# A change to a kernel

A Trainium2 kernel in raw Bass. Each change is traced through the code before it is run; then its result is given, and at the end why.

## The inputs

From the reference program:

~~~python
D_MODEL = 1024
BATCH = 1
SEQ = 1024
DEPTH = 1
DA_HEADS = 4
DA_HEAD_DIM = 64
DA_V_DIM = 2 * DA_HEAD_DIM
DA_QK_WIDTH = DA_HEADS * 2 * DA_HEAD_DIM
DA_WIDTH = DA_HEADS * DA_V_DIM
Q_BLOCK = 128
HB_HEADS = 4
HB_HEAD_DIM = 64
HB_WIDTH = HB_HEADS * HB_HEAD_DIM
MAX_NEG_LOGIT = 80.0
GC_HEADS = 4
GC_KEY_DIM = 32
GC_VAL_DIM = 64
GC_KEY_WIDTH = GC_HEADS * GC_KEY_DIM
GC_WIDTH = GC_HEADS * GC_VAL_DIM
GC_GATE_RANK = 16
GC_GATE_NORMALIZER = 16.0
CHUNK = 64
N_BRANCH = 3
D_FF = 4 * D_MODEL
N_MOD = 6
EPS = 1e-6
IN_SIZES = (DA_QK_WIDTH, DA_QK_WIDTH, DA_WIDTH,
            HB_WIDTH, HB_WIDTH, HB_WIDTH, HB_WIDTH, HB_WIDTH,
            GC_KEY_WIDTH, GC_KEY_WIDTH, GC_WIDTH, GC_WIDTH,
            GC_GATE_RANK, GC_GATE_RANK,
            N_BRANCH * D_MODEL)
D_IN = (2 * DA_QK_WIDTH + DA_WIDTH + 5 * HB_WIDTH + 2 * GC_KEY_WIDTH + 2 * GC_WIDTH
        + 2 * GC_GATE_RANK + N_BRANCH * D_MODEL)
DEPTH_2 = 2
HEAD_DIM = 64
ROPE_THETA = 500000.0
GRID_W = 64
def setup_inputs(seed=0):
    out = dict(first_inputs(seed))
    for name, value in second_inputs(seed + 1).items():
        if name != "x":
            out[name + "_2"] = value
    return out
def setup_inputs(seed=0):
    import zlib
    import numpy as np
    out = dict(_drawn_inputs(seed))
    spreads = {}
    factors = {'diff_subln_g': 4.325,
     'hgrn_norm_g': 4.165,
     'gla_gate_b': 4.848,
     'gla_norm_g': 4.706,
     'norm_mix_2': 2.85,
     'even_gmlp_norm_2': 4.384,
     'even_b_spatial_2': 4.292,
     'odd_cq_norm_2': 8.0,
     'odd_ckv_norm_2': 8.0,
     'odd_dq_norm_2': 8.0,
     'odd_dk_norm_2': 8.0,
     'final_norm_2': 2.837}
    for name, (base, spread) in spreads.items():
        noise = np.random.default_rng([zlib.crc32(name.encode()), seed]).standard_normal(out[name].shape)
        drawn = base * np.exp(spread * noise) if base else spread * noise
        out[name] = __import__('jax').numpy.asarray(drawn.astype(out[name].dtype))
    for name, factor in factors.items():
        out[name] = (out[name] * factor).astype(out[name].dtype)
    return out
~~~

## The kernel

This version passes the check below. Parts that the changes do not touch are left out, as marked.

~~~python
import concourse.bass as bass
from concourse import mybir
from concourse.alu_op_type import AluOpType as ALU
from contextlib import ExitStack
import numpy as np
F32 = mybir.dt.float32
F32R = mybir.dt.float32r
U32 = mybir.dt.uint32
U8 = mybir.dt.uint8
ACT = mybir.ActivationFunctionType
AX = mybir.AxisListType
P = 128
S = 1024
D = 1024
NT = S // P
KD = D // P
HALF = 512
EPS = 1e-6
SLOT = KD * HALF
RING = 4
MLA_W, MLA_AT = 8 * 320, 10
LOWEST = -3.0e38
EVEN_W = KD * 3 * P
class Stage:
    def __init__(self, nc, name):
        self.nc, self.name, self.ctx, self.sems = nc, name, ExitStack(), []
    def __enter__(self):
        return self
    def __exit__(self, *exc):
        self.ctx.__exit__(*exc)
        self.nc.clear_and_free_semaphores(self.sems)
        self.nc.all_engine_barrier()
    def sb(self, name, shape, dt=F32):
        return self.ctx.enter_context(self.nc.sbuf_tensor(f"{self.name}_{name}", shape, dt))
    def ps(self, name, shape):
        return self.ctx.enter_context(self.nc.psum_tensor(f"{self.name}_{name}", shape, F32))
    def sem(self, name):
        self.sems.append(self.nc.alloc_semaphore(f"{self.name}_{name}"))
        return self.sems[-1]
    def block(self):
        return self.ctx.enter_context(self.nc.Block())
class Steps:
    def __init__(self, eng, sem):
        self.eng, self.sem, self.n, self.base = eng, sem, 0, 0
# ... lines 45 to 48 left out
    def turn(self, i, per):
        self.start, self.per, self.base = self.n, per, i * per
# ... lines 51 to 56 left out
        self.buf, self.buf_r = twin_buffer(nc, ctx, "ring", [P, RING, SLOT])
# ... lines 58 to 60 left out
        self.limit = self.total
# ... lines 62 to 64 left out
    def take(self, count):
        first, self.used = self.used, self.used + count
        return first
    def slot(self, g, k, n):
        return self.buf[:, g % RING, 0:k * n].rearrange("p (k n) -> p k n", k=k)
    def wait(self, eng, g, i=0, per=0):
# ... lines 71 to 108 left out
        first = m["ring"].take(NCH)
# ... lines 110 to 112 left out
        bias, mod = st.sb("bias", [P, NCH, HALF]), st.sb("mod", [P, NCH, HALF])
        acc = st.sb("acc", [P, 2, HALF])
        h, g = st.sb("h", [P, 2, D]), st.sb("gain", [P, D])
        ss, rs = st.sb("ss", [P, NT]), st.sb("rs", [P, NT])
        out, TP = st.ps("out", [P, 2, HALF]), st.ps("tp", [P, 2, KD, P])
# ... lines 118 to 123 left out
        block = st.block()
        NORMED = {4: (0,), 5: (1, 2), 6: (3,), 7: (4, 5), 8: (6,), 9: (7,)}
        flat = mod[:, :, :].rearrange("p c n -> p (c n)")
        shift, scale = flat[:, 0:D], flat[:, D:2 * D]
# ... lines 128 to 130 left out
        def _(sp):
            for t in range(NT):
                sp.dma_start(x[:, t, :], m["x"][t * P:(t + 1) * P, :]).then_inc(x_in[t], 16)
            m["ring"].feed(sp)
        @block.gpsimd
        def _(pool):
            pool.dma_start(ccol[:], m["c_col"]).then_inc(loaded, 16)
            pool.dma_start(g[:], m["norm_mix_g"]).then_inc(loaded, 16)
            pool.dma_start(m["ident"][:], m["ident_dram"]).then_inc(m["ident_in"], 16)
            pool.memset(bias[:, :, :].rearrange("p c n -> p (c n)"), 0.0).then_inc(zeroed, 1)
            pool.wait_ge(zeroed, 1)
            pool.dma_start(bias[0:1, :, :].rearrange("p c n -> p (c n)"), m["ada_b"][0:1, :]).then_inc(bias_in, 16)
            for c in range(4, NCH, 2):
                pool.wait_ge(added, c + 2)
                pool.dma_start(m["mod"][0:1, c * HALF:(c + 2) * HALF], flat[0:1, c * HALF:(c + 2) * HALF])\
                    .then_inc(stored, 16)
            pool.wait_ge(stored, 16 * (NCH - 4) // 2)
# ... lines 148 to 173 left out
            def take(c):
                dve.wait_ge(summed, c + 1)
                m["ring"].release(dve)
                dve.tensor_copy(mod[:, c, :], out[:, c % 2, :]).then_inc(added, 1)
            def norm(t):
                if t >= 2:
                    dve.wait_ge(turned_up, t - 1)
                step(dve.scalar_tensor_tensor(h[:, t % 2, :], x[:, t, :], rs[:, t:t + 1], g[:], ALU.mult, ALU.mult))
                dve.tensor_tensor(h[:, t % 2, :], h[:, t % 2, :], shift, ALU.add).then_inc(h_ready, 1)
# ... lines 183 to 223 left out
        turned, K2 = out is None, KD // 2
        x, g, junk = st.sb("x", [P, NT, D]), st.sb("gain", [P, D]), st.sb("junk", [P, D])
        ss, rs = st.sb("ss", [P, NT]), st.sb("rs", [P, NT])
        TP = st.ps("tp", [P, 2, KD, P])
# ... lines 228 to 231 left out
        block = st.block()
        @block.sync
        def _(sp):
            for t in range(NT):
                sp.dma_start(x[:, t, :], src[t * P:(t + 1) * P, :]).then_inc(x_in[t], 16)
                if t == 0:
                    sp.dma_start(g[:], gain).then_inc(gain_in, 16)
            m["ring"].feed(sp)
            if out is not None:
                for t in range(NT):
                    sp.wait_ge(h_ready, t + 1)
                    sp.dma_start(out[t * P:(t + 1) * P, :], x[:, t, :]).then_inc(stored, 16)
                sp.wait_ge(stored, 16 * NT)
# ... lines 245 to 274 left out
                    dve.tensor_copy(m["hT"][:, K2:KD, (t - 3) * P:(t - 2) * P], TP[:, (t - 3) % 2, K2:KD, :])\
# ... lines 276 to 278 left out
            def _(pe):
                for t in range(NT):
                    pe.wait_ge(h_ready, t + 1)
                    if t >= 2:
                        pe.wait_ge(act_took, t - 1)
                        pe.wait_ge(dve_took, t - 1)
                    for k in range(KD):
                        ins = pe.transpose(TP[:, t % 2, k, :], x[:, t, k * P:(k + 1) * P], m["ident"][:])
                    ins.then_inc(turned_up, 1)
# ... lines 288 to 305 left out
class Attention:
    def __init__(self, st, units, maps, scale, bias=None):
        self.units, self.maps, self.scale, self.bias = units, maps, scale, bias
        self.n_sc = 2 * maps
        self.S = st.ps("scores", [P, 4, HALF])
        self.TP = st.ps("turned", [P, NT, P])
        self.O = st.ps("outs", [P, 2, HALF])
        self.sc = st.sb("sc", [P, self.n_sc, S])
        self.pT = st.sb("pT", [P, 2, NT, P])
        self.nm = st.sb("nm", [P, self.n_sc])
        self.wait_taker = st.sb("wait_taker", [P, 1])
        self.rs = st.sb("rs", [P, 4 * maps])
        self.ri = st.sb("ri", [P, 4 * maps])
        (self.scored, self.s_free, self.shifted, self.exped, self.mixed, self.turned_p, self.tp_free,
         self.sc_free, self.evacuated, self.pv_done, self.out_done) = (
            st.sem(x) for x in ("scored", "s_free", "shifted", "exped", "mixed", "turned_p", "tp_free",
                                "sc_free", "evacuated", "pv_done", "out_done"))
# ... lines 323 to 334 left out
    def pe(self, pe, i, queries, keys, values, ident):
        U, M = self.units, self.maps
# ... lines 337 to 361 left out
    def act(self, act, i):
        U, M = self.units, self.maps
# ... lines 364 to 385 left out
    def dve_steps(self):
        U, M = self.units, self.maps
        return U * M * (0 if self.bias is not None else 1) + U * (2 if M == 2 else 0) + U
    def dve(self, dve, i, step, out, bias=None, minus_lam=None):
        U, M = self.units, self.maps
# ... lines 391 to 428 left out
def turn_over(pe, psum, src, ident, done, free, tiles=range(KD)):
# ... lines 430 to 435 left out
def take_turned(act, psum, dst, done, free, tiles=range(KD)):
# ... lines 437 to 440 left out
def gemm_stage(nc, m):
    with Stage(nc, "even_gemm") as st:
        NS, WIDE, NB = 6, 3 * P, 2
        N, SIZE, HEADS = NS * NT, KD * WIDE, 2 * NB
# ... lines 445 to 452 left out
        A, TP = st.ps("acc", [P, 4, HALF]), st.ps("tp", [P, 2, HALF])
# ... lines 454 to 462 left out
        block = st.block()
# ... lines 464 to 562 left out
def odd_gemm_stage(nc, m):
    with Stage(nc, "odd_gemm") as st:
        QR, KR, RO = 256, 128, 32
        LOW, WIDE, NB, HEADS, VW = QR + KR + RO, 3 * P + 64, 3, 6, 64
        N = 2 * NT
        first = m["ring"].take(1)
        slots = [(first + j) % RING for j in range(RING)]
        buf, buf_r = m["ring"].buf, m["ring"].buf_r
        widths = (LOW, WIDE, WIDE)
        low = buf[:, slots[3], 0:NT * LOW].rearrange("p (t c) -> p t c", c=LOW)
# ... lines 573 to 586 left out
        A, TP, CT = st.ps("acc", [P, 4, HALF]), st.ps("tp", [P, 2, HALF]), st.ps("ct", [P, 2, HALF])
# ... lines 588 to 605 left out
        block = st.block()
# ... lines 607 to 643 left out
        def _(pe):
            pe.wait_ge(m["ident_in"], 16)
            def tile(g, s_, t):
# ... lines 647 to 652 left out
                toks = slice(t * P, (t + 1) * P)
# ... lines 654 to 688 left out
        def _(act):
            def cast_h(q):
                toks = slice(q * 2 * P, (q + 1) * 2 * P)
# ... lines 692 to 748 left out
        def _(dve):
            step = Steps(dve, stepped)
            def low_h(q):
                toks = slice(q * 2 * P, (q + 1) * 2 * P)
                dve.wait_ge(h_cast, q + 1)
                dve.tensor_tensor(h_low[:, :, toks], m["hT"][:, :, toks], h_high[:, :, toks].bitcast(F32), ALU.subtract)\
# ... lines 755 to 795 left out
            for n in range(N):
# ... lines 797 to 801 left out
                turned = tmp[:, 0:NB, :].rearrange("p a (g c) -> p (a g) c", c=64)
# ... lines 803 to 826 left out
def mla_gemm_stage(nc, m, slot):
    with Stage(nc, "mla_gemm") as st:
        G, W, RO = 4, 96, 32
        N = 2 * NT
# ... lines 831 to 833 left out
        KN, V_AT, NB = G * W, G * W + G * 64, 5
# ... lines 835 to 838 left out
        A, TP = st.ps("acc", [P, 4, HALF]), st.ps("tp", [P, 2, 2 * G, P])
# ... lines 840 to 843 left out
        block = st.block()
# ... lines 845 to 866 left out
        def _(pe):
            for n in range(N + 1):
                if n < N:
# ... lines 870 to 872 left out
                    toks, b = slice(t * P, (t + 1) * P), 2 * (n % 2)
# ... lines 874 to 878 left out
                if n >= 1:
# ... lines 880 to 888 left out
                    pe.transpose(TP[:, i % 2, 4, :], x[:, i % 3, 2 * P:KN], m["ident"][:]).then_inc(xt_done, 1)
        @block.scalar
        def _(act):
            for n in range(N + 1):
# ... lines 893 to 900 left out
                if n >= 1:
# ... lines 902 to 905 left out
                    if i % 2 == 0:
                        act.activation(y_rope[:], TP[0:RO, 0, NB, :], ACT.Copy)
                    act.activation(y[:, i % 2, :, :], TP[:, i % 2, 0:NB, :], ACT.Copy).then_inc(y_in, 1)
        @block.vector
        def _(dve):
            step = Steps(dve, stepped)
            dve.wait_ge(par_in, 32)
            for n in range(N):
                t = n // 2
                dve.wait_ge(x_in, n + 1)
                q = x[:, n % 3, 2 * P:KN].rearrange("p (h c) -> p h c", c=RO)
                c4, s4 = (u[:, t * 16:(t + 1) * 16].unsqueeze(1).to_broadcast([P, G, 16]) for u in (cos, sin))
                tm = [tmp[:, j, :].rearrange("p (h c) -> p h c", c=16) for j in range(4)]
                rope(step, dve, q[:, :, 0:16], q[:, :, 16:32], c4, s4, tm)
# ... lines 920 to 927 stand in the diff
            qk, qk_low, qk_high = m["ring"].buf[:, 0:2, :], m["ring"].buf_r[:, 0:2, :], m["ring"].buf_r[:, 2:4, :]
        else:
            qk, qk_low = twin_buffer(nc, st.ctx, f"{kind}_qk", [P, 2, 2, S])
            qk_high = st.sb("qk_high", [P, 2, 2, S], F32R)
        VW = 64 if kind == "gqa" else P
# ... lines 933 to 939 stand in the diff
        SA = st.ps("scores", [P, 4, HALF])
        TP = st.ps("turned", [P, 2, 4, P])
        OR = st.ps("outs", [P, 2, HALF])
        (table_in, high, low, scored, shifted, exped, t_done, ev_act, ev_dve, inverse, wide, r_done, r_in, pv_done,
         normed) = (
            st.sem(x) for x in ("table_in", "high", "low", "scored", "shifted", "exped", "t_done", "ev_act", "ev_dve",
# ... lines 946 to 952 stand in the diff
        def pair_of(t_, p):
            if not mla:
                return t_[:, p % 2, :, :]
            return t_[:, p % 2, 0:KR.stop if p == 0 else QR.stop]
# ... lines 957 to 972 stand in the diff
                    for hd in range(2):
                        for half in range(2):
                            r = 64 * hd + 32 * half
                            sp.dma_start(qk[r:r + 32, b, QR], m["qkT"][5 * g + 4, 64 * j + 32 * hd:64 * j + 32 * hd + 32, :])\
                              .then_inc(qk_in[b], 16)
                            if p == 0:
                                sp.dma_start(qk[r:r + 32, 0, KR], m["qkT"][10, 0:32, half * HALF:(half + 1) * HALF])\
                                  .then_inc(kr_in, 16)
                else:
                    for what, of in ((0, 16 + 3 * (p // 2) + p % 2), (1, 16 + 3 * (p // 2) + 2)):
                        sp.dma_start(qk[:, b, what, :], m["qkT"][of, :, :]).then_inc(qk_in[b], 16)
                if p >= 2:
                    sp.wait_ge(pv_done, NT * (p - 1))
                c = HALF + 64 * (p // 2) if kind == "gqa" else P * p
                sp.dma_start(v[:, b, :, :], m["v"][:, c:c + VW].rearrange("(t p) c -> p t c", p=P))\
                  .then_inc(v_in[b], 16)
                if p == 1 and not mla:
                    m["ring"].feed(sp)
        @block.tensor
        def _(pe):
            for n in range(-1, N + 1):
                if n + 1 < N:
                    p, qb = divmod(n + 1, NT)
                    b = p % 2
                    if qb == 0:
                        pe.wait_ge(low, p + 1)
                    if n >= 0:
                        pe.wait_ge(shifted, 2 * (n + 1))
                    toks = slice(qb * P, (qb + 1) * P)
# ... lines 1002 to 1006 left out
                    for half in range(2):
                        cols = slice(half * HALF, (half + 1) * HALF)
                        for j, (q_, k_) in enumerate(passes):
                            for hd in range(2):
# ... lines 1011 to 1013 left out
                                if half == 1 and j == 2 and not mla:
                                    ins.then_inc(scored, 1)
# ... lines 1016 to 1024 left out
                def turn(hd):
                    u = 2 * n + hd
                    pe.wait_ge(exped, u + 1)
                    for half in range(2):
                        if u >= 1:
                            pe.wait_ge((ev_act, ev_dve)[half], u)
                        for k in range(4):
                            kb = 4 * half + k
                            ins = pe.transpose(TP[:, half, k, :], sc[:, u % 3, kb * P:(kb + 1) * P], m["ident"][:])
                        ins.then_inc(t_done, 1)
                if 0 <= n < N:
                    turn(0)
                if n >= 1:
# ... lines 1038 to 1045 left out
                    if w % NT == 0:
                        pe.wait_ge(v_in[b], 16 * (w // NT // 2 + 1))
                    pe.wait_ge(ev_act, 2 * w + 2)
                    pe.wait_ge(ev_dve, 2 * w + 2)
# ... lines 1050 to 1054 left out
                    ins.then_inc(pv_done, 1)
# ... lines 1056 to 1058 left out
        def _(act):
            def take(u):
                act.wait_ge(t_done, 2 * u + 1)
                if u >= 3:
                    act.wait_ge(pv_done, (u - 3) // 2 + 1)
                act.activation(pT[:, u % 3, 0:4, :], TP[:, 0, :, :], ACT.Copy).then_inc(ev_act, 1)
            def exp(u):
                act.wait_ge(shifted, u + 1)
                act.activation(sc[:, u % 3, :], sc[:, u % 3, :], ACT.Exp, bias=nm[:, u % 4:u % 4 + 1], scale=-1.0,
                               accum_out=rs[:, u % 8:u % 8 + 1]).then_inc(exped, 1)
            for n in range(-1, N + 1):
                if n == -1 or (n % NT == 5 and n // NT + 1 < PAIRS):
                    p = n // NT + 1
                    act.wait_ge(qk_in[p % 2], 16 * LOADS * (p // 2 + 1))
                    if p >= 2:
                        act.wait_ge(scored, 2 * NT * (p - 1))
                    if mla and p == 0:
                        act.wait_ge(kr_in, 64)
                    act.activation(pair_of(qk_high, p), pair_of(qk, p), ACT.Copy).then_inc(high, 1)
                if 0 <= n < N:
                    take(2 * n)
                if n + 1 < N:
                    exp(2 * n + 2)
                if 0 <= n < N:
                    take(2 * n + 1)
                if 0 <= n < N:
                    c = 2 * (n % 4)
                    act.wait_ge(inverse, n + 1)
                    if n >= 2:
                        act.wait_ge(r_done, n - 1)
                    act.activation(rib[:, n % 2, :].rearrange("p (h c) -> p h c", h=2),
                                   ri[:, c:c + 2].unsqueeze(2).to_broadcast([P, 2, 64]), ACT.Copy).then_inc(wide, 1)
                if n + 1 < N:
                    exp(2 * n + 3)
                if n >= 1 and n % 2 == 0:
                    g = n // 2 - 1
                    act.wait_ge(pv_done, n)
                    if g >= 1:
                        act.wait_ge(normed, g)
# ... lines 1098 to 1117 stand in the diff
                if u >= 3:
                    dve.wait_ge(pv_done, (u - 3) // 2 + 1)
                dve.tensor_copy(pT[:, u % 3, 4:8, :], TP[:, 1, :, :]).then_inc(ev_dve, 1)
            for n in range(-1, N + 1):
                if n == -1 or (n % NT == 6 and n // NT + 1 < PAIRS):
                    p = n // NT + 1
                    dve.wait_ge(high, p + 1)
                    dve.tensor_tensor(pair_of(qk_low, p), pair_of(qk, p), pair_of(qk_high, p).bitcast(F32), ALU.subtract)\
                       .then_inc(low, 1)
                if n + 1 < N:
                    shift(2 * n + 2)
                if 0 <= n < N:
                    take(2 * n)
                if n + 1 < N:
                    shift(2 * n + 3)
                if 0 <= n < N:
                    dve.wait_ge(exped, 2 * n + 2)
                    c = 2 * (n % 4)
                    if n >= 4:
                        dve.wait_ge(wide, n - 3)
                    dve.reciprocal(ri[:, c:c + 2], rs[:, c:c + 2]).then_inc(inverse, 1)
                    take(2 * n + 1)
                if n >= 1 and n % 2 == 0:
                    g = n // 2 - 1
                    p, o = g // 4, (g % 4) * 2 * P
# ... lines 1143 to 1148 stand in the diff
        buf, buf_r = m["ring"].buf, m["ring"].buf_r
        w_high = st.sb("w_high", [P, 2, SLOT], F32R)
        o_high, o_low = st.sb("o_high", [P, KD, S], F32R), m["hT_r"]
        raw = st.sb("raw", [P, KEEP, 3, HALF])
        merged = m["oN"]
        tp = st.ps("tp", [P, 2, KD, P])
        U = st.ps("up", [P, 4, HALF])
        turned, o_cast, o_split, w_cast, w_split, u_done, u_free, sig_done, summed, stepped = (
            st.sem(x) for x in ("turned", "o_cast", "o_split", "w_cast", "w_split", "u_done", "u_free", "sig_done",
                                "summed", "stepped"))
        raw_in = [st.sem(f"raw_in{b}") for b in range(KEEP)]
        block = st.block()
        ROWS = (range(0, 4), range(4, 6), range(6, 8))
        HT, N = NT // 2, 2 * KD
        LATER = {0: (4,), 1: (5,), 2: (6, 7)}
        def unit(g):
            return divmod(g, KD)
        def chunk(t_, ct):
            return t_[:, ct // 4, :].rearrange("p (k n) -> p k n", k=KD)[:, :, (ct % 4) * P:(ct % 4 + 1) * P]
        @block.sync
        def _(sp):
            for g in range(N):
                th, ct = unit(g)
                if g >= KEEP:
                    sp.wait_ge(summed, g - KEEP + 1)
                sp.dma_start(raw[:, g % KEEP, :, :], m["gates"].rearrange("(b c) p s -> p b c s", b=3)
                             [:, :, ct, th * HALF:(th + 1) * HALF]).then_inc(raw_in[g % KEEP], 16)
                if g == KEEP:
                    m["ring"].feed(sp)
        @block.tensor
        def _(pe):
            def turn(t):
                if t >= 2:
                    pe.wait_ge(o_split, t - 1)
                for k in range(KD):
                    ins = pe.transpose(tp[:, t % 2, k, :], m["oN"][:, t, k * P:(k + 1) * P], m["ident"][:])
                ins.then_inc(turned, 1)
# ... lines 1186 to 1207 left out
        def _(act):
            def take(t):
                act.wait_ge(turned, t + 1)
                act.activation(o_high[:, :, t * P:(t + 1) * P], tp[:, t % 2, :, :], ACT.Copy).then_inc(o_cast, 1)
            def cast(ct):
                act.wait_ge(m["up_in"][ct // 4], 16)
                act.activation(chunk(w_high, ct), chunk(buf, ct), ACT.Copy).then_inc(w_cast, 1)
# ... lines 1215 to 1256 left out
def diff_gemm_stage(nc, m):
    with Stage(nc, "diff_gemm") as st:
        NS, N, KEEP = 5, 3 * NT, 3
        buf, buf_r = m["ring"].buf, m["ring"].buf_r
        h_high = buf_r[:, 2:4, :].rearrange("p a n -> p (a n)").rearrange("p (k s) -> p k s", k=KD)
        more, more_r = twin_buffer(nc, st.ctx, "diff_gemm_more", [P, 2, SLOT])
        raw = [t_[:, b, :] for t_ in (buf, more) for b in range(2)]
        low = [t_[:, b, :] for t_ in (buf_r, more_r) for b in range(2)]
# ... lines 1265 to 1267 left out
        A = st.ps("acc", [P, 4, HALF])
# ... lines 1269 to 1273 left out
        block = st.block()
        def high(s_):
# ... lines 1276 to 1344 left out
        def _(dve):
            def low_w(s_):
                dve.wait_ge(w_cast, s_ + 2)
                dve.tensor_tensor(of(low, s_), of(raw, s_), high(s_).bitcast(F32), ALU.subtract).then_inc(w_split, 1)
            for part in range(2):
                dve.wait_ge(w_cast, part + 1)
                dve.tensor_tensor(half_of(of(low, 0), part), half_of(of(raw, 0), part), half_of(high(0), part).bitcast(F32),
                                  ALU.subtract).then_inc(w_split, 1)
            for s_ in range(1, NS):
                low_w(s_)
def diff_stage(nc, m):
    with Stage(nc, "diff") as st:
        H, N = 4, 4 * NT
        qk, qk_low = twin_buffer(nc, st.ctx, "diff_qk", [P, 2, 2, S])
        qk_high = m["ring"].buf_r[:, 2, :].rearrange("p (b a s) -> p b a s", b=2, a=2)
        v = st.sb("v", [P, NT, HALF])
        sc = st.sb("sc", [P, 4, S])
        mixes = m["ring"].buf[:, 3, 0:2 * S].rearrange("p (b s) -> p b s", b=2)
        pT = st.sb("pT", [P, 2, NT, P])
        table = st.sb("table", [P, 2, 1920])
        nm, rs, ri, mix = st.sb("nm", [P, 4]), st.sb("rs", [P, 8]), st.sb("ri", [P, 8]), st.sb("mix", [P, 2])
# ... lines 1366 to 1368 left out
        SA = st.ps("scores", [P, 4, HALF])
        TP = st.ps("turned", [P, 2, 4, P])
        O = st.ps("outs", [P, 2, HALF])
        (par_in, v_in, high, low, scored, shifted, exped, mixed, t_done, ev, pv_done, normed, root_in, root, stepped) = (
            st.sem(x) for x in ("par_in", "v_in", "high", "low", "scored", "shifted", "exped", "mixed", "t_done", "ev",
                                "pv_done", "normed", "root_in", "root", "stepped"))
        qk_in = [st.sem(f"qk_in{b}") for b in range(2)]
        table_in = [st.sem(f"table_in{b}") for b in range(2)]
        block = st.block()
# ... lines 1378 to 1397 left out
        def _(pe):
            for n in range(-1, N + 2):
                if n + 1 < N:
                    h, qb = divmod(n + 1, NT)
# ... lines 1402 to 1406 left out
                    qh, kh = qk_high[:, b, 0, qb * P:(qb + 1) * P], qk_high[:, b, 1, :]
                    ql, kl = qk_low[:, b, 0, qb * P:(qb + 1) * P], qk_low[:, b, 1, :]
# ... lines 1409 to 1439 left out
        def _(act):
            act.wait_ge(root_in, 1)
            act.activation(lam[:, 0:2], lam[:, 0:2], ACT.Exp).then_inc(root, 1)
            def exp(u):
                act.wait_ge(shifted, u + 1)
                act.activation(sc[:, u % 4, :], sc[:, u % 4, :], ACT.Exp, bias=nm[:, u % 4:u % 4 + 1], scale=-1.0,
                               accum_out=rs[:, u % 8:u % 8 + 1]).then_inc(exped, 1)
# ... lines 1447 to 1529 left out
def out_norm_stage(nc, m, name, src, gain, gate=None, scale=None, shift=None, turned=range(KD), keep=None, layer=None, ahead=None, o_turned_in=None,
                   halves=False):
    with Stage(nc, name) as st:
        first = m["ring"].take(2)
        o_turned_in = m["hT"] if o_turned_in is None else o_turned_in
        KEEP, mod = 3, scale is not None
        buf, buf_r = m["ring"].buf, m["ring"].buf_r
# ... lines 1537 to 1541 left out
        sc, sh, gt = h[:, 1, :], st.sb("shift", [P, D]), st.sb("gate", [P, D])
        ss, rs = st.sb("ss", [P, NT]), st.sb("rs", [P, NT])
        TP, Y, TH = st.ps("tp", [P, 2, KD, P]), st.ps("y_ps", [P, 2, HALF]), st.ps("th", [P, KD, P])
# ... lines 1545 to 1555 left out
        block = st.block()
# ... lines 1557 to 1582 left out
        def _(pool):
            for t in range(NT):
                pool.wait_ge(added, 2 * t + 2)
                pool.dma_start(m["x1"][t * P:(t + 1) * P, :], x[:, t % KEEP, :]).then_inc(stored[t % KEEP], 16)
                if keep is not None:
                    pool.wait_ge(h_ready, t + 1)
                    pool.dma_start(keep[t * P:(t + 1) * P, :], h[:, t % 2, :]).then_inc(kept[t % 2], 16)
            if keep is None:
                for b in range(KEEP):
                    pool.wait_ge(stored[b], 16 * len(range(b, NT, KEEP)))
# ... lines 1593 to 1740 left out
        buf, buf_r = m["ring"].buf, m["ring"].buf_r
# ... lines 1742 to 1749 left out
        ss, rs = st.sb("ss", [P, 2, NT]), st.sb("rs", [P, 2, NT])
# ... lines 1751 to 1763 left out
        block = st.block()
        NZ, NY = 2 * F, 2 * NT
        @block.sync
        def _(sp):
            sp.dma_start(x[:], m["x1"].rearrange("(t p) d -> p t d", p=P)).then_inc(x_in, 16)
            sp.dma_start(gt[:], m["mod"][0:1, 5 * D:6 * D].to_broadcast([P, D])).then_inc(x_in, 16)
            with sp.Fori(0, TURNS - 1) as i:
                sp.wait_ge(z_done, i * NZ + NZ)
                mlp_load(m, sp, 0, bass.ds(i * 2 + 2, 1))
                sp.wait_ge(y_done, i * NY + NY)
                mlp_load(m, sp, 1, bass.ds(i * 2 + 3, 1))
            sp.wait_ge(z_done, TURNS * NZ)
            sp.dma_start(g_final, m["final_norm_g"]).then_inc(gains_in, 16)
            sp.dma_start(g_even, m["norm_mix_2_0"]).then_inc(gains_in, 16)
            m["ring"].feed(sp)
        @block.gpsimd
        def _(pool):
            for t in range(NT):
                pool.wait_ge(x1_ready, t + 1)
                pool.dma_start(m["x1"][t * P:(t + 1) * P, :], x[:, t, :]).then_inc(stored, 16)
            pool.wait_ge(stored, 16 * NT)
# ... lines 1785 to 1950 left out
        first = m["ring"].take(1)
        buf, buf_r = m["ring"].buf, m["ring"].buf_r
# ... lines 1953 to 1965 left out
        block = st.block()
        @block.sync
        def _(sp):
            for t, src in ((gn, m["even_gmlp_norm_2"]), (ws, m["w_spatial"]), (bs, m["b_spatial"])):
                sp.dma_start(t[:], src).then_inc(par_in, 16)
            sp.dma_start(buf[:, 1, 0:EVEN_W], m["w_even"][0, :, :]).then_inc(m["even_in"], 16)
            m["ring"].feed(sp)
# ... lines 1973 to 1994 left out
        def _(act):
            m["ring"].wait(act, first)
            for j in range(4):
                act.activation(quarter(w_high, j), quarter(buf[:, slot, :], j), ACT.Copy).then_inc(w_cast, 1)
            for t in range(NT):
                act.wait_ge(z_done, t + 1)
                act.activation(z[:, t, :], Z[:, t % 4, :], ACT.Gelu_apprx_tanh).then_inc(z_free, 1)
            m["ring"].release(act)
            act.wait_ge(root_in, 1)
            act.activation(ss[:, :, :], ss[:, :, :], ACT.Sqrt).then_inc(root, 1)
# ... lines 2005 to 2034 left out
        first = m["ring"].take(2)
        buf, buf_r, ready = m["ring"].buf, m["ring"].buf_r, m["ring"].ready
# ... lines 2037 to 2072 left out
        block = st.block()
# ... lines 2074 to 2076 left out
        LOADS = (("N", 0, (0,)), ("T", 1, (0, 1)), ("T", 1, (2,)), ("gate", 0, (0, 1)), ("gate", 1, (0, 1)),
                 ("T", 2, (0, 1)), ("T", 2, (2,))) + tuple(("gate", g, (0, 1)) for g in range(2, 12))
# ... lines 2079 to 2122 left out
            return max(b for b, tile in enumerate(TILES) if tile[0] == what and (what == "N" or tile[1] == u)) + 1
# ... lines 2124 to 2184 left out
        def _(pool):
            for b in range(len(TILES)):
                for later in split_after(b):
                    high, low, raw = region(later)
                    pool.wait_ge(w_cast, later)
                    pool.tensor_tensor(low, raw, high.bitcast(F32), ALU.subtract).then_inc(w_split, 1)
# ... lines 2191 to 2434 left out
                dve.tensor_tensor(h_low[:, :, toks], m["hT"][:, :, toks], h_high[:, :, toks].bitcast(F32), ALU.subtract)\
# ... lines 2436 to 2614 left out
def moe_stage(nc, m, layer):
    with Stage(nc, f"moe{layer}") as st:
        NE, CAP, EJ, K4 = 16, P, 4, 4
        TURNS = NE // EJ
        first = m["ring"].take(3 * NE)
# ... lines 2620 to 2627 left out
        gates, rows = st.sb("gates", [P, NE]), st.sb("rows", [P, NE], U32)
# ... lines 2629 to 2632 left out
        buf, buf_r = m["ring"].buf, m["ring"].buf_r
# ... lines 2634 to 2637 left out
        TP, AP_ = st.ps("xt_ps", [P, 4, P]), st.ps("at_ps", [P, 4, P])
        G, U, Y = st.ps("g_ps", [P, 2, HALF]), st.ps("u_ps", [P, 2, HALF]), st.ps("y_ps", [P, 2, HALF])
# ... lines 2640 to 2648 left out
        block = st.block()
# ... lines 2650 to 2653 left out
        def w_views(n, k):
            high, low = w_high[n % RING], buf_r[:, (first + n) % RING, :]
            return [v.rearrange("p (k n) -> p k n", k=k) for v in (high, low)]
        @block.sync
        def _(sp):
            sp.dma_start(wr[:].rearrange("p k n -> p (k n)"), (m["w_router_0"], m["w_router_1"])[layer]).then_inc(wr_in, 16)
            m["ring"].feed(sp)
# ... lines 2661 to 2765 left out
        def _(act):
            def cast(i, n):
                m["ring"].wait(act, first + n, i, SLOTS)
                act.activation(w_high[n % RING], buf[:, (first + n) % RING, :], ACT.Copy).then_inc(w_cast, 1)
# ... lines 2770 to 2800 left out
            def body(i, more):
                for j in range(EJ):
# ... lines 2803 to 2817 left out
                    for half in range(2):
# ... lines 2819 to 2821 left out
                        act.activation(y[:, j % 2, half * HALF:(half + 1) * HALF], Y[:, half, :], ACT.Copy,
                                       scale=gates[:, bass.ds(EJ * i + j, 1)]).then_inc(y_in, 1)
            per_turn(act, TURNS, body)
        @block.vector
        def _(dve):
            step = Steps(dve, stepped)
            def low(i, n):
# ... lines 2829 to 2842 left out
            for n in range(2):
                tiles = slice(n * NT // 2, (n + 1) * NT // 2)
# ... lines 2845 to 2910 left out
def build_program(nc, m, out):
    with ExitStack() as ctx:
        m["mod"] = nc.dram_tensor("mod_rows", (1, 6 * D), F32, kind="Internal").ap()
        m["x1"] = nc.dram_tensor("x_rows", (S, D), F32, kind="Internal").ap()
        m["qkT"] = nc.dram_tensor("qk_turned", (22, P, S), F32, kind="Internal").ap()
        m["v"] = nc.dram_tensor("v_rows", (S, 768), F32, kind="Internal").ap()
        m["gs"] = nc.dram_tensor("gate_rows", (S, HALF), F32, kind="Internal").ap()
        m["gates"] = nc.dram_tensor("branch_gates", (3 * KD, P, S), F32, kind="Internal").ap()
        m["h"] = nc.dram_tensor("h_rows", (S, D), F32, kind="Internal").ap()
        m["ring"] = Ring(nc, ctx, m["w_all"])
        m["hT"], m["hT_r"] = twin_buffer(nc, ctx, "hT", [P, KD, S])
        m["oN"], m["oN_r"] = twin_buffer(nc, ctx, "oN", [P, NT, D])
        m["ident_dram"], m["ident"] = m["ident"], ctx.enter_context(nc.sbuf_tensor("identity", [P, P], F32))
# ... lines 2924 to 2926 left out
        m["v_in"] = ctx.enter_context(nc.semaphore("v_in"))
        m["x1_stored"] = [[ctx.enter_context(nc.semaphore(f"x1_stored{l}_{b}")) for b in range(3)] for l in range(2)]
        m["h_kept"] = [[ctx.enter_context(nc.semaphore(f"h_kept{l}_{b}")) for b in range(2)] for l in range(2)]
        m["up_in"] = [ctx.enter_context(nc.semaphore(f"up_in{j}")) for j in range(2)]
        m["ring"].limit = 12
        mod_norm_stage(nc, m)
        scans_stage(nc, m)
        m["ring"].skip(8)
        m["ring"].limit = BEFORE_MLP
        diff_gemm_stage(nc, m)
        diff_stage(nc, m)
        merge_stage(nc, m)
        out_norm_stage(nc, m, "out", m["x"], m["norm_mlp_g"], gate=2, scale=4, shift=3, turned=(), ahead=mlp_ahead(m),
                       o_turned_in=m["oN"], halves=True)
        m["ring"].limit = BEFORE_MLP + 1
# ... lines 2942 to 2949 stand in the diff
        mla_gemm_stage(nc, m, odd_gemm_stage(nc, m))
        heads_stage(nc, m, "mla")
        m["ring"].limit = m["ring"].total
        heads_stage(nc, m, "gqa")
        out_norm_stage(nc, m, "out_odd", m["x1"], m["norm_ffn_2_1"], turned=(), keep=m["h"], layer=1)
        moe_stage(nc, m, 1)
        norm_stage(nc, m, "norm_last", m["x1"], m["final_norm_2"], out=out[0, :, :])
def slot_of(w, k, n):
    out = np.zeros((P, SLOT), np.float32)
    out[:, :k * n] = w.reshape(k, P, n).transpose(1, 0, 2).reshape(P, k * n)
    return out
BEFORE_MLP = 12 + 2 + 8 + 2
# ... lines 2962 to 2972 left out
    for half in range(2):
# ... lines 2974 to 3028 left out
    for name, p_, half, theta in (("even", pos, 8, 500000.0), ("mla", pos, 16, 500000.0),
                                  ("row", pos // 64, 16, 10000.0), ("col", pos % 64, 16, 10000.0)):
# ... lines 3031 to 3087 left out
~~~

## The check

Each version is built for the chip and then run in the instruction-level simulator with its race detector on. The run must end, and the outputs must be finite and agree with the reference within bounds. A version can fail by a data race, a semaphore race, a deadlock, NaN or inf, wrong values, a read of memory that it has not written, or a refusal by the build. The simulator fills memory that was never written with NaN and refuses most reads of bytes that still belong to an earlier tile. The race detector takes semaphore waits and drains, with what follows from them, as order. Queue order serves between TensorE's matmuls and transposes, except in the row-tile case below; on another engine it does not order a compute instruction's write after an earlier compute instruction's read, whatever the distance. It also counts as data races, when nothing orders them, two engines on one PSUM bank and 32-partition quadrant, reads included; two matmuls from different row tiles of one tiling mode into one bank and quadrant; and two Pool instructions in which different Q7 cores both read or both write the same 16 partitions, the cores being counted from each operand's start partition. A wait on an engine's compute instruction covers its earlier compute instructions. Most reads of SBUF or PSUM bytes last written under another tensor's name are refused, padding included.

## Change 1, to the kernel above

~~~diff
--- before.py
+++ after.py
@@ -920,8 +920,8 @@
                 dve.nop().then_inc(x_ready, 1)
 def heads_stage(nc, m, kind):
     with Stage(nc, kind) as st:
-        even, mla = kind == "even", kind == "mla"
-        PAIRS, K0 = {"even": (6, 0), "mla": (4, 0), "gqa": (4, 4)}[kind]
+        mla = kind == "mla"
+        PAIRS, K0 = 4, 0 if mla else 4
         N = PAIRS * NT
         scale = 96.0 ** -0.5 if mla else 0.125
         if mla:
@@ -933,7 +933,7 @@
         v = st.sb("v", [P, 2, NT, VW])
         sc = st.sb("sc", [P, 3, S])
         pT = st.sb("pT", [P, 3, NT, P])
-        table = st.sb("table", [P, 1920 if even else S])
+        table = st.sb("table", [P, S])
         nm, rs, ri, rib = st.sb("nm", [P, 4]), st.sb("rs", [P, 8]), st.sb("ri", [P, 8]), st.sb("rib", [P, 2, P])
         rsb = st.sb("rsb", [P, 2 * P])
         wait_taker = st.sb("wait_taker", [P, 4])
@@ -946,7 +946,7 @@
                                 "inverse", "wide", "r_done", "r_in", "pv_done", "normed"))
         qk_in = [st.sem(f"qk_in{b}") for b in range(2)]
         v_in = [st.sem(f"v_in{b}") for b in range(2)]
-        LOADS = {"even": 1, "mla": 6, "gqa": 2}[kind]
+        LOADS = 6 if mla else 2
         QR, KR = slice(2 * S, 3 * S), slice(3 * S, 3 * S + HALF)
         if mla:
             kr_in = st.sem("kr_in")
@@ -957,16 +957,11 @@
         block = st.block()
         @block.sync
         def _(sp):
-            if even:
-                sp.dma_start(table[:], m["dilated"]).then_inc(table_in, 16)
             for p in range(PAIRS):
                 b = p % 2
                 if p >= 2:
                     sp.wait_ge(scored, 2 * NT * (p - 1))
-                if even:
-                    sp.dma_start(qk[:, b, :, :], m["qkT"][2 * p:2 * p + 2, :, :].rearrange("a p n -> p a n"))\
-                      .then_inc(qk_in[b], 16)
-                elif mla:
+                if mla:
                     g, j = divmod(p, 2)
                     for a in range(2):
                         sp.dma_start(qk[:, b, a * S:(a + 1) * S], m["qkT"][5 * g + 2 * a + j, :, :]).then_inc(qk_in[b], 16)
@@ -1098,20 +1093,16 @@
                     act.activation(rsb[:], OR[:, g % 2, 2 * P:4 * P], ACT.Copy).then_inc(r_in, 1)
         @block.vector
         def _(dve):
-            if even:
-                dve.wait_ge(table_in, 16)
-            else:
-                dve.memset(table[:], 0.0).then_inc(table_in, 1)
-                dve.wait_ge(table_in, 1)
+            dve.memset(table[:], 0.0).then_inc(table_in, 1)
+            dve.wait_ge(table_in, 1)
             def shift(u):
                 dve.wait_ge(scored, u + 1)
                 if u >= 3:
                     dve.wait_ge(t_done, 2 * (u - 3) + 2)
-                c = 896 - P * (u // 2 % NT) if even else 0
                 dve.memset(wait_taker[:, u % 4:u % 4 + 1], 0.0)
                 dve.tensor_tensor_reduce(out=sc[:, u % 3, :],
                                          in0=SA[:, 2 * (u % 2):2 * (u % 2) + 2, :].rearrange("p a n -> p (a n)"),
-                                         in1=table[:, c:c + S], scale=-scale, scalar=-LOWEST, op0=ALU.add, op1=ALU.min,
+                                         in1=table[:], scale=-scale, scalar=-LOWEST, op0=ALU.add, op1=ALU.min,
                                          accum_out=nm[:, u % 4:u % 4 + 1]).then_inc(shifted, 1)
             def take(u):
                 dve.wait_ge(t_done, 2 * u + 2)
@@ -1143,6 +1134,219 @@
                     dve.wait_ge(r_in, g + 1)
                     dve.tensor_tensor(m["hT"][:, K0 + p, o:o + 2 * P], OR[:, g % 2, 0:2 * P], rsb[:], ALU.mult)\
                        .then_inc(normed, 1)
+def even_stage(nc, m):
+    with Stage(nc, "even") as st:
+        PAIRS, NEAR, CLS = 6, 2 * P, 4
+        N, SUB, WIN = PAIRS * NT, P // CLS, 384
+        LEN = S // CLS
+        SCALE = 0.125
+        spare = [(m["ring"].used + 2 + j) % RING for j in range(2)]
+        raw = m["ring"].buf[:, spare[0], :].rearrange("p (b w s) -> p b w s", b=2, w=2)
+        qk_high = m["ring"].buf_r[:, spare[1], :].rearrange("p (b w s) -> p b w s", b=2, w=2)
+        qk_low = st.sb("qk_low", [P, 2, 2, S], F32R)
+        v_near, v_class = st.sb("v_near", [P, 2, 11, P]), st.sb("v_class", [P, 2, 2, CLS, P])
+        sc, pT = st.sb("sc", [P, 4, HALF]), st.sb("pT", [P, 4, 4, P])
+        table, wide_table = st.sb("table", [P, 1088]), st.sb("wide_table", [P, 1920])
+        nm, rs, ri = st.sb("nm", [P, 8]), st.sb("rs", [P, 8]), st.sb("ri", [P, 8])
+        o = st.sb("o", [P, 2, P])
+        wait_taker = st.sb("wait_taker", [P, 4])
+        SA, TP = st.ps("scores", [P, 4, HALF]), st.ps("turned", [P, 2, 4, P])
+        O, OT = st.ps("outs", [P, 4, P]), st.ps("outs_turned", [P, 4, P])
+        (near_in, wide_in, masked, class_in, high, low, scored, shifted, exped, t_done, ev_act, ev_dve, inverse, pv_done,
+         normed, o_turned, taken) = (
+            st.sem(x) for x in ("near_in", "wide_in", "masked", "class_in", "high", "low", "scored", "shifted", "exped",
+                                "t_done", "ev_act", "ev_dve", "inverse", "pv_done", "normed", "o_turned", "taken"))
+        qk_in = [st.sem(f"qk_in{b}") for b in range(2)]
+        v_in = [st.sem(f"v_in{b}") for b in range(2)]
+        block = st.block()
+        def first_key(qb):
+            return min(max(P * qb - 64, 0), S - NEAR)
+        def near_tiles(qb):
+            return {0: (7, 8), NT - 1: (9, 10)}.get(qb, (qb - 1, qb))
+        def times_of(qb):
+            near, cls = P + first_key(qb) - P * qb, WIN + (896 - P * qb) // CLS
+            return table[:, near:near + 2 * (cls - near)].rearrange("p (w c) -> p w c", w=2)[:, :, 0:NEAR]
+        def by_class(t_):
+            return t_.rearrange("p (b i r) -> p b r i", b=NT, r=CLS)
+        @block.sync
+        def _(sp):
+            for p in range(PAIRS):
+                b = p % 2
+                if p >= 2:
+                    sp.wait_ge(scored, 2 * NT * (p - 1))
+                sp.dma_start(raw[:, b, :, :], m["qkT"][2 * p:2 * p + 2, :, :].rearrange("a p n -> p a n")).then_inc(qk_in[b], 16)
+                if p == 0:
+                    rows = m["dilated"].rearrange("(i r) n -> r i n", r=CLS)
+                    for r in range(CLS):
+                        sp.dma_start(table[SUB * r:SUB * r + SUB, 0:WIN], rows[r, :, 896 - P:896 - P + WIN]).then_inc(near_in, 16)
+                    for r in range(CLS):
+                        sp.dma_start(wide_table[SUB * r:SUB * r + SUB, :], rows[0, :, :]).then_inc(wide_in, 16)
+                if p >= 2:
+                    sp.wait_ge(pv_done, NT * (p - 1))
+                v = m["v"][:, P * p:P * p + P]
+                for tiles, first in ((slice(0, 7), 64), (slice(7, 9), 0), (slice(9, 11), S - NEAR)):
+                    count = (tiles.stop - tiles.start) * P
+                    sp.dma_start(v_near[:, b, tiles, :], v[first:first + count, :].rearrange("(t p) c -> p t c", p=P))\
+                      .then_inc(v_in[b], 16)
+                for half in range(2):
+                    sp.dma_start(v_class[:, b, half, :, :],
+                                 v[half * HALF:(half + 1) * HALF, :].rearrange("(p r) c -> p r c", r=CLS)).then_inc(v_in[b], 16)
+                if p == 1:
+                    m["ring"].feed(sp)
+        @block.tensor
+        def _(pe):
+            def scores(n):
+                p, qb = divmod(n, NT)
+                b, toks = p % 2, slice(qb * P, (qb + 1) * P)
+                if qb == 0:
+                    pe.wait_ge(low, 2 * (p + 1))
+                if n >= 2:
+                    pe.wait_ge(shifted, 2 * (n - 1))
+                for r in range(CLS):
+                    for hd in range(2):
+                        d = slice(64 * hd, 64 * hd + 64)
+                        pe.matmul(SA[SUB * r:SUB * r + SUB, 2 * (n % 2) + hd, NEAR:HALF], raw[d, b, 0, toks][:, r::CLS],
+                                  raw[d, b, 1, r::CLS], start=True, stop=True)
+                keys = slice(first_key(qb), first_key(qb) + NEAR)
+                (qh, kh), (ql, kl) = ((t_[:, b, 0, toks], t_[:, b, 1, keys]) for t_ in (qk_high, qk_low))
+                for j, (q_, k_) in enumerate(((qh, kh), (qh, kl), (ql, kh))):
+                    for hd in range(2):
+                        d = slice(64 * hd, 64 * hd + 64)
+                        ins = pe.matmul(SA[:, 2 * (n % 2) + hd, 0:NEAR], q_[d, :], k_[d, :], start=j == 0, stop=j == 2)
+                        if j == 2:
+                            ins.then_inc(scored, 1)
+            def turn(u):
+                n, hd = divmod(u, 2)
+                pe.wait_ge(exped, u + 1)
+                if n >= 1:
+                    pe.wait_ge((ev_act, ev_dve)[hd], n)
+                for k in range(4):
+                    ins = pe.transpose(TP[:, hd, k, :], sc[:, u % 4, k * P:(k + 1) * P], m["ident"][:])
+                ins.then_inc(t_done, 1)
+            def values(w):
+                p, qb = divmod(w, NT)
+                b = p % 2
+                if qb == 0:
+                    pe.wait_ge(v_in[b], 16 * 5 * (p // 2 + 1))
+                if w >= 2:
+                    pe.wait_ge(normed, w - 1)
+                for hd in range(2):
+                    pe.wait_ge((ev_act, ev_dve)[hd], w + 1)
+                    pt, c = pT[:, (2 * w + hd) % 4, :, :], slice(64 * hd, 64 * hd + 64)
+                    for k, t in enumerate(near_tiles(qb)):
+                        pe.matmul(O[:, w % 2, c], pt[:, k, :], v_near[:, b, t, c], start=k == 0, stop=False)
+                    for half in range(2):
+                        for r in range(CLS):
+                            i = slice(SUB * r, SUB * r + SUB)
+                            ins = pe.matmul(O[i, w % 2, c], pt[:, 2 + half, i], v_class[:, b, half, r, c], start=False,
+                                            stop=half == 1)
+                ins.then_inc(pv_done, 1)
+            def turn_out(w):
+                pe.wait_ge(normed, w + 1)
+                if w >= 2:
+                    pe.wait_ge(taken, w - 1)
+                pe.transpose(OT[:, w % 2, :], o[:, w % 2, :], m["ident"][:]).then_inc(o_turned, 1)
+            for n in range(-1, N + 2):
+                if n + 1 < N:
+                    scores(n + 1)
+                if 0 <= n < N:
+                    turn(2 * n)
+                if n >= 2:
+                    turn_out(n - 2)
+                if 1 <= n <= N:
+                    values(n - 1)
+                if 0 <= n < N:
+                    turn(2 * n + 1)
+        @block.scalar
+        def _(act):
+            def cast(p):
+                b = p % 2
+                act.wait_ge(qk_in[b], 16 * (p // 2 + 1))
+                if p >= 2:
+                    act.wait_ge(scored, 2 * NT * (p - 1))
+                act.activation(qk_high[:, b, 0, :].rearrange("p (b r i) -> p b r i", b=NT, r=CLS), by_class(raw[:, b, 0, :]), ACT.Copy)\
+                   .then_inc(high, 1)
+                act.activation(qk_high[:, b, 1, :], raw[:, b, 1, :], ACT.Copy).then_inc(high, 1)
+            def exp(u):
+                act.wait_ge(shifted, u + 1)
+                act.activation(sc[:, u % 4, :], sc[:, u % 4, :], ACT.Exp, bias=nm[:, u % 8:u % 8 + 1], scale=-1.0,
+                               accum_out=rs[:, u % 8:u % 8 + 1]).then_inc(exped, 1)
+            def take(n):
+                act.wait_ge(t_done, 2 * n + 1)
+                if n >= 2:
+                    act.wait_ge(pv_done, n - 1)
+                act.activation(pT[:, 2 * n % 4, :, :], TP[:, 0, :, :], ACT.Copy).then_inc(ev_act, 1)
+            def take_out(w):
+                p, qb = divmod(w, NT)
+                act.wait_ge(o_turned, w + 1)
+                act.activation(m["hT"][:, p, qb * P:(qb + 1) * P].rearrange("p (i r) -> p r i", r=CLS),
+                               OT[:, w % 2, :].rearrange("p (r i) -> p r i", r=CLS), ACT.Copy).then_inc(taken, 1)
+            cast(0)
+            act.wait_ge(wide_in, 16 * CLS)
+            act.activation(table[:, WIN:WIN + 480], wide_table[:, 0::CLS], ACT.Copy).then_inc(class_in, 1)
+            for n in range(-1, N + 2):
+                if n >= 0 and n % NT == 5 and n // NT + 1 < PAIRS:
+                    cast(n // NT + 1)
+                if 0 <= n < N:
+                    take(n)
+                if n + 1 < N:
+                    exp(2 * n + 2)
+                if n >= 2:
+                    take_out(n - 2)
+                if n + 1 < N:
+                    exp(2 * n + 3)
+        @block.vector
+        def _(dve):
+            def split_low(p):
+                b = p % 2
+                dve.wait_ge(high, 2 * p + 1)
+                dve.tensor_tensor(qk_low[:, b, 0, :].rearrange("p (b r i) -> p b r i", b=NT, r=CLS), by_class(raw[:, b, 0, :]),
+                                  qk_high[:, b, 0, :].bitcast(F32).rearrange("p (b r i) -> p b r i", b=NT, r=CLS),
+                                  ALU.subtract).then_inc(low, 1)
+                dve.wait_ge(high, 2 * p + 2)
+                dve.tensor_tensor(qk_low[:, b, 1, :], raw[:, b, 1, :], qk_high[:, b, 1, :].bitcast(F32), ALU.subtract)\
+                   .then_inc(low, 1)
+            def shift(u):
+                dve.wait_ge(scored, u + 1)
+                if u >= 4:
+                    dve.wait_ge(t_done, u - 3)
+                dve.memset(wait_taker[:, u % 4:u % 4 + 1], 0.0)
+                dve.tensor_tensor_reduce(out=sc[:, u % 4, :].rearrange("p (w c) -> p w c", w=2),
+                                         in0=SA[:, u % 4, :].rearrange("p (w c) -> p w c", w=2),
+                                         in1=times_of(u // 2 % NT), scale=-SCALE, scalar=-LOWEST, op0=ALU.add, op1=ALU.min,
+                                         accum_out=nm[:, u % 8:u % 8 + 1]).then_inc(shifted, 1)
+            def take(n):
+                dve.wait_ge(t_done, 2 * n + 2)
+                if n >= 2:
+                    dve.wait_ge(pv_done, n - 1)
+                dve.tensor_copy(pT[:, (2 * n + 1) % 4, :, :], TP[:, 1, :, :]).then_inc(ev_dve, 1)
+            def norm(w):
+                c = 2 * (w % 4)
+                dve.wait_ge(pv_done, w + 1)
+                dve.wait_ge(inverse, w + 1)
+                if w >= 2:
+                    dve.wait_ge(o_turned, w - 1)
+                dve.tensor_tensor(o[:, w % 2, :].rearrange("p (h c) -> p h c", h=2), O[:, w % 2, :].rearrange("p (h c) -> p h c", h=2),
+                                  ri[:, c:c + 2].unsqueeze(2).to_broadcast([P, 2, 64]), ALU.mult).then_inc(normed, 1)
+            split_low(0)
+            dve.wait_ge(near_in, 16 * CLS)
+            for r in range(CLS):
+                dve.memset(table[SUB * r:SUB * r + SUB, r:WIN:CLS], -1e30).then_inc(masked, 1)
+            dve.wait_ge(masked, CLS)
+            dve.wait_ge(class_in, 1)
+            for n in range(-1, N + 1):
+                if n >= 0 and n % NT == 6 and n // NT + 1 < PAIRS:
+                    split_low(n // NT + 1)
+                if n + 1 < N:
+                    shift(2 * n + 2)
+                if n >= 1:
+                    norm(n - 1)
+                if n + 1 < N:
+                    shift(2 * n + 3)
+                if 0 <= n < N:
+                    dve.wait_ge(exped, 2 * n + 2)
+                    dve.reciprocal(ri[:, 2 * (n % 4):2 * (n % 4) + 2], rs[:, 2 * (n % 4):2 * (n % 4) + 2]).then_inc(inverse, 1)
+                    take(n)
 def merge_stage(nc, m):
     with Stage(nc, "merge") as st:
         KEEP = 2
@@ -2942,8 +3146,9 @@
         mlp_stage(nc, m)
         spatial_stage(nc, m)
         gemm_stage(nc, m)
+        m["ring"].limit = BEFORE_MLP + 1 + 2
+        even_stage(nc, m)
         m["ring"].limit = BEFORE_MLP + 1 + 2 + 48 + 1
-        heads_stage(nc, m, "even")
         out_norm_stage(nc, m, "out_even", m["x1"], m["norm_ffn_2_0"], turned=range(6, 8), keep=m["h"], layer=0)
         moe_stage(nc, m, 0)
         norm_stage(nc, m, "norm_odd", m["x1"], m["norm_mix_2_1"])
~~~

### Trace

1. Hunks in order.
- Hunks 1 to 5, `heads_stage`: the `even` branches go; `PAIRS, K0`, `table` [P, S], `LOADS`, the `table_in` load and `in1=table[:]` are touched.
- Hunk 6, new `even_stage`: ring slots `spare`, SBUF `qk_low`, `v_near`, `v_class`, `sc`, `pT`, `table`, `wide_table`, `o`; PSUM `SA`, `TP`, `O`, `OT`; 21 semaphores.
- Hunk 7: `limit` is lowered around `even_stage`, which replaces `heads_stage(nc, m, "even")`.

2. `heads_stage`. `PAIRS, K0 = 4, 0 if mla else 4` parses as (4, (0 if mla else 4)), the old values. The only removed wait, `dve.wait_ge(table_in, 16)`, belonged to the removed load.

3. PSUM space. `SA` is 4×512×4 B = 8 KiB, one bank per index. `TP` is 4 KiB, one bank per head. `O` is 4×128×4 B = 2 KiB and `OT` 2 KiB. The total is 16 KiB, all 8 banks, so with no gaps possible each tensor is bank-aligned. Both slots `O[:, 0]` and `O[:, 1]` lie in one bank, and both slots of `OT` lie in one bank.

4. SBUF. New tiles in KiB: `qk_low` 16, `v_near` 11, `v_class` 8, `sc` 8, `pT` 8, `table` 4.25, `wide_table` 7.5, `o` 1, about 64. The old even stage held qk 16, qk_high 16, v 8, sc 12, pT 12, table 7.5, about 72 if the twins alias. No growth. `twin_buffer` and `Ring.feed` are left out, so the use of the `spare` slots cannot be checked against the feed.

5. Does slot alternation keep engines apart in bank `O`? The Trainium skill page "PSUM — Partial Sum Buffer" says two engines on one bank and quadrant collide even at disjoint columns. TensorE writes `O[:, w % 2, c]` in `values(w)`; VectorE reads `O[:, w % 2, :]` in `norm(w)`, all 128 partitions.
- `values(w)` waits `normed >= w - 1` for w ≥ 2, which covers `norm(w-2)` only.
- The TensorE loop runs `turn_out(n - 2)` before `values(n - 1)`. With w = n−1 this is `turn_out(w-1)`, with `pe.wait_ge(normed, w)`.
- w=1 (n=2): `turn_out(0)` waits normed ≥ 1, so `norm(0)` is done. w=20: normed ≥ 20 covers `norm(19)`. w=47 (n=48): normed ≥ 47.
- In the other direction, `norm(w)` waits `pv_done >= w + 1`, on the last matmul, and matmuls complete in program order.
The wait in `turn_out` closes bank `O`.

6. The same question for bank `OT`. TensorE writes `OT[:, w % 2, :]` in `turn_out(w)`; ScalarE reads it in `take_out(w)` after `o_turned >= w + 1`. `turn_out(w)` waits `taken >= w - 1` only for w ≥ 2, which covers `take_out(w-2)`. Is `take_out(w-1)`, reading the other slot of the same bank, ordered before the transpose by another chain?
- ScalarE trip n issues `take(n)`, `exp(2n+2)`, `take_out(n-2)`, `exp(2n+3)`. So `take_out(w-1)` sits in trip w+1, after `exp(2w+4)` and before `exp(2w+5)`.
- TensorE trip n = w+2 issues `scores(w+3)`, `turn(2w+4)`, `turn_out(w)`.
- `turn(2w+4)` waits `exped >= 2w+5`, which is `exp(2w+4)`, one instruction before the read. It also waits `ev_act >= w+2`, which is `take(w+1)`, earlier again.
- `scores(w+3)` waits `shifted >= 2w+4`, which is `shift(2w+3)` in VectorE trip w. `turn_out(w)` waits for `norm(w)` in VectorE trip w+1. The VectorE waits up to there are `exped >= 2w+2`, `t_done >= 2w+2`, `pv_done >= w+1`, `inverse >= w+1` (raised by VectorE itself), `o_turned >= w-1`, `scored >= 2w+5` and, at a new pair, `high` (raised by a `cast` in an earlier ScalarE trip). They reach TensorE only as far as `scores(w+2)` in trip w+1, which issues before `turn_out(w-1)` and so knows nothing of `take_out(w-1)`. The `low` wait at qb = 0 reaches a `cast` issued some trips earlier.
- w=1: trip 3 on TensorE has no `taken` wait. It knows `exp(6)` and `take(2)`. ScalarE trip 2 is `take(2)`, `exp(6)`, `take_out(0)`, `exp(7)`. The read of columns 0–127 of `OT` and the write of columns 128–255 have no order.
- w=20: `taken >= 19` gives `take_out(18)`; `take_out(19)` follows `exp(44)` and is not covered.
- w=47 (n=49): `taken >= 46` gives `take_out(45)`; `take_out(46)` is open.
The increment of `exp(6)` releases `turn(6)` just as ScalarE moves to `take_out(0)`. Two engines share a bank and all four quadrants with no order between them, which the check counts as a data race.

7. `SA`. `scores(n)` writes banks `2*(n%2)+hd`, and `shift(u)` reads bank u%4, the same index. For n=2, `shifted >= 2` covers `shift(0)` and `shift(1)`. The heads are row tiles 0–63 and 64–127 and write different banks. The near group's `start` clears bits of the bank but leaves the class columns' data, and those groups are finished. `scored` rises on the j=2 matmul of each head, after the class matmuls. This closes.

8. Accumulation in `O`. Head 0's `start` covers all quadrants and its group ends before head 1's `start`. The class matmuls with `start=False` add onto bits just set. Output partitions start at 0, 32, 64, 96 with full 128 rows, so they are column tiles, which the TensorE page allows.

9. `TP`, `sc`, `pT`. `turn(u)` waits `ev_act` or `ev_dve >= n`, the previous read of that head's bank; each head has its own bank and reader. `shift(u)` waits `t_done >= u - 3`, which is `turn(u-4)` on the same slot. `take(n)` waits `pv_done >= n - 1`, which is `values(n-2)` on the same `pT` slot. All three hold.

10. `table`. DMAs write 0:384, the copy writes 384:864 (1920/4 = 480). `times_of(0)`: near 128, cls 608, windows 128:384 and 608:864, slice end 1088, the tile width. qb=3: near 64, cls 512. qb=7: near 0, cls 384, second window 384:640. Only written columns are read, after `masked` and `class_in`.

11. Casts. `cast(p)` waits `qk_in` and `scored >= 16(p-1)`. `split_low(p)` inherits that through `high`. The `raw` reload for p=2 waits `scored >= 16`, and those matmuls waited `low >= 2`. `v_in` counts 5 DMAs per pair and is waited at multiples of 80, with reloads held by `pv_done`.

12. `ri`. `reciprocal(n)` overwrites columns read by `norm(n-4)` on the same engine. `norm(n-1)` earlier in the trip waits `o_turned >= n-2`, which is `turn_out(n-3)`, and that waited `normed >= n-2`. The overwrite is ordered.

13. Deadlock. In trip 2, `turn_out(0)` needs `norm(0)`, which needs `values(0)` from trip 1 and the reciprocal of VectorE trip 0. No cycle appears there.

14. Weighing. The `OT` bank conflict of step 6 lacks an ordering on every schedule and first arises at `turn_out(1)` against `take_out(0)`. A build refusal of the strided operands or a fault in the ring slots would come earlier, but the printed lines show neither. Wrong values would show only at the end. The run is expected to stop with a data race.

Verdict before the run: it fails with a data race (chance of passing: 6 in 100).

### Result

The version failed with a data race.

~~~text
PsumBankConflict: PSUM bank conflict (core 0): PE WRITE(even_outs_turned) and the earlier Activation READ(even_outs_turned) both use PSUM bank 7, partitions 0-31, and nothing orders them: the earlier instruction is Activation instruction #690 and engine PE is only synchronized with Activation instructions through #689.
Prior Instruction I-16673 : ACT Activation wait:S[even_o_turned]>=1 out=[dt.float32@hT_set:[[8192, 128], [1, 4], [4, 32]]] in=[dt.float32@even_outs_turned_set:[[512, 128], [1, 128]], 0, 1, 0] func=ActivationFunctionType.Copy  update:S[even_taken]++1
Current Instruction I-14258 :  PE Matmult wait:S[even_normed]>=2 out=[dt.float32@even_outs_turned_set+128:[[512, 128], [1, 128]]] in=[dt.float32@identity_set:[[128, 128], [1, 128]], dt.float32@even_o_set+128:[[256, 128], [1, 128]]] start_tensor_calc=True stop_tensor_calc=True is_transpose=True tile_size=(128, 128) tile_position=(0, 0)  update:S[even_o_turned]++1
~~~

## Trying a fix

Step 6 found this fault: the message's Activation #690 is `take_out(0)`, the PE transpose waiting `S[even_normed]>=2` is `turn_out(1)`, and #689 is `exp(6)`. Both slots of `OT` share bank 7, so `turn_out(w)` must wait for `take_out(w-1)`.

~~~diff
--- before.py
+++ after.py
@@ -1244,6 +1244,6 @@
             def turn_out(w):
                 pe.wait_ge(normed, w + 1)
-                if w >= 2:
-                    pe.wait_ge(taken, w - 1)
+                if w >= 1:
+                    pe.wait_ge(taken, w)
                 pe.transpose(OT[:, w % 2, :], o[:, w % 2, :], m["ident"][:]).then_inc(o_turned, 1)
             for n in range(-1, N + 2):
~~~

`taken >= w` covers every earlier read of bank `OT`, and `o_turned` orders the other direction. No cycle appears: `take_out(w-1)` needs `turn_out(w-1)`, `scores(w+2)` and `turn(2w+2)`, all issued in TensorE trip w+1, before `turn_out(w)`. Space is unchanged. The remaining risk is a fault hidden so far, in the ring slots, the class matmuls' accumulation, or the values; recounted slots and waits show none. Chance of passing: 85 in 100.

The patched version passed the check.

The run confirms that `pe.wait_ge(taken, w)` from w = 1 orders each transpose into `OT` after `take_out(w-1)`, that no cycle arises and that the check finds no further fault; the patched version was not run on a chip. The try's recount of the ring slots rests on `Ring.feed` and `twin_buffer`, which are left out, so the printed lines alone do not bear it out. It cures the fault. It gives up the overlap of `turn_out(w)` with the read of the other slot. Bank `O` needs no such change: `turn_out(w)` already waits for `norm(w)` before `values(w+1)`.

## Why change 1 failed

The deciding rule comes from the Trainium skill page "PSUM — Partial Sum Buffer": two engines on one bank and quadrant collide even at disjoint columns. Before the change, `OR = st.ps("outs", [P, 2, HALF])` in `heads_stage` gave each slot a whole bank. By that page, a chip raises `PSUM_COLLISION` and the reader can get wrong data whenever the two accesses overlap in time (not run).

The trace in hindsight. The forecast of a data race was right. Steps 3 and 6 decided it: the pair named for w=1 is the pair reported.

One sentence of step 6 is false: "They reach TensorE only as far as `scores(w+2)`". The wait `pv_done >= w+1` reaches `values(w)`, issued after `turn_out(w-1)`. `values(w)` waits on ScalarE only for `ev_act >= w+1`, which is `take(w)`, so the finding stands.

Step 4 rested on the left-out `twin_buffer` and `Ring.feed`. The first run shows that the build accepts the strided operands. The patched version leaves the `spare` slots, `table` windows and casts unchanged and passes, which settles those doubts for the simulator only.

To carry over. When a change double-buffers a PSUM tile by `w % 2`, compute whether both slots fall in one 2 KiB bank. If they do and the accesses share a quadrant, the TensorE write for w must be ordered against the other engine's read for w−1, before or after it, and not only after the read for w−2. A wait of its own or an earlier wait on the same engine can give that order, as `turn_out(w-1)` does for `values(w)`. Where nothing orders the two either way, add such an order or give each slot its own bank or its own quadrants.
